# A change to a kernel

A Trainium2 kernel in raw Bass. Each change is traced through the code before it is run; then its result is given, and at the end why.

## The inputs

From the reference program:

~~~python
D_MODEL = 1024
BATCH = 1
SEQ = 512
DEPTH = 2
N_MEM = 256
D_FF = 2816
EPS = 1e-6
ROPE_THETA = 10000.0
GLA_HEADS = 4
GLA_DK = 64
GLA_DV = 128
GLA_RANK = 16
GLA_TAU = 16.0
GLA_CHUNK = 64
GLA_WIDTH = GLA_HEADS * GLA_DV
S5_GROUP = 16
S5_WIDTH = D_MODEL - GLA_WIDTH
S5_GROUPS = S5_WIDTH // S5_GROUP
S5_STATE = 64
S5_DT_MIN = 0.001
S5_DT_MAX = 0.1
ATT_HEADS = 8
ATT_KV_HEADS = 2
ATT_HEAD_DIM = D_MODEL // ATT_HEADS
IDX_HEADS = 8
IDX_DIM = 64
TOPK_MAX = 256
Q_BLOCK = 128
XA_HEADS = 4
XA_HEAD_DIM = D_MODEL // XA_HEADS
N_EVEN = (DEPTH + 1) // 2
N_ODD = DEPTH // 2
EV_SIZES = (GLA_HEADS * GLA_DK, GLA_HEADS * GLA_DK, GLA_WIDTH, GLA_WIDTH, GLA_RANK, S5_WIDTH)
OD_SIZES = (ATT_HEADS * ATT_HEAD_DIM, ATT_KV_HEADS * ATT_HEAD_DIM, ATT_KV_HEADS * ATT_HEAD_DIM,
            IDX_HEADS * IDX_DIM, IDX_DIM, IDX_HEADS)
EV_IN = sum(EV_SIZES)
OD_IN = sum(OD_SIZES)
kernel_name = "hybrid_gla_s5_dsa_macaron_memxattn"
~~~

The reference program's inputs, by name, type and shape:

~~~text
x: float32 [1, 512, 1024]
mem: float32 [1, 256, 1024]
positions: int32 [1, 512]
ffn1_norm: float32 [2, 1024]
ffn1_w_gate: float32 [2, 1024, 2816]
ffn1_w_up: float32 [2, 1024, 2816]
ffn1_w_down: float32 [2, 2816, 1024]
mix_norm: float32 [2, 1024]
ev_w_in: float32 [1, 1024, 2064]
ev_w_out: float32 [1, 1024, 1024]
gla_w_alpha: float32 [1, 16, 256]
gla_b_alpha: float32 [1, 256]
gla_norm: float32 [1, 128]
s5_lambda_re: float32 [1, 32, 64]
s5_lambda_im: float32 [1, 32, 64]
s5_log_dt: float32 [1, 32]
s5_B_re: float32 [1, 32, 64, 16]
s5_B_im: float32 [1, 32, 64, 16]
s5_C_re: float32 [1, 32, 16, 64]
s5_C_im: float32 [1, 32, 16, 64]
s5_D: float32 [1, 32, 16]
s5_w_glu: float32 [1, 512, 512]
s5_b_glu: float32 [1, 512]
od_w_in: float32 [1, 1024, 2120]
od_w_out: float32 [1, 1024, 1024]
xa_norm: float32 [2, 1024]
mem_norm: float32 [1024]
xa_wq: float32 [2, 1024, 1024]
xa_wk: float32 [2, 1024, 1024]
xa_wv: float32 [2, 1024, 1024]
xa_wo: float32 [2, 1024, 1024]
ffn2_norm: float32 [2, 1024]
ffn2_w_gate: float32 [2, 1024, 2816]
ffn2_w_up: float32 [2, 1024, 2816]
ffn2_w_down: float32 [2, 2816, 1024]
final_norm: float32 [1024]
~~~

## The kernel

This version passes the check below. Parts that the changes do not touch are left out, as marked.

~~~python
from contextlib import ExitStack
import numpy as np
import concourse.bass as bass
from concourse import mybir
F32 = mybir.dt.float32
F32R = mybir.dt.float32r
I32 = mybir.dt.int32
ALU = mybir.AluOpType
ACT = mybir.ActivationFunctionType
AX = mybir.AxisListType
P = 128
T = 512
D = 1024
KC = D // P
MEM = 256
FF = 2816
FC = FF // P
EPS = 1e-6
BLK = 1024
# ... lines 20 to 27 left out
QB = T // P
TOPK = 128
# ... lines 30 to 33 left out
TAKEN = -3.0e38
# ... lines 35 to 41 left out
def kv_block(l, t):
    return 275 + t if l else 83 + t + (2 if t >= 3 else 0)
# ... lines 44 to 61 left out
           ("n7", 8), ("h3", FC)]
BEFORE = {name: sum(n for _, n in _SPLITS[:i]) for i, (name, _) in enumerate(_SPLITS)}
X_LO_NORM = [BEFORE[f"n{i}"] for i in range(8)]
X_LO_HID = [BEFORE[f"h{i}"] for i in range(4)]
# ... lines 66 to 72 stand in the diff
V_GLAN = 80
V_BALPHA = 81
V_D = 83
V_BGLU = 87
# ... lines 77 to 92 left out
A_O = A_S + 4 * T
A_ODV = OD_TILES * T
A_SC = A_ODV + 2 * T
A_TAB = FC * T
A_POS = A_TAB + 4 * T
A_P = A_TAB + 4 * T
A_P1 = A_TAB
A_PT = 10 * T
A_XP = 8 * T
A_XPT = A_XP + 4 * T
def build_trunk(nc, xT, memT, pos, vecs, w_alpha, s5b, s5c, mats, mask, rows, stream, out):
    with ExitStack() as ctx:
        def sb(name, shape, dt=F32):
            return ctx.enter_context(nc.sbuf_tensor(name, shape, dt))
        sems = {}
        def S(name):
            if name not in sems:
                sems[name] = ctx.enter_context(nc.semaphore(name))
            return sems[name]
        ps = ctx.enter_context(nc.psum_tensor("ps", [P, 8, T], F32))
        h = sb("h", [P, KC, T])
        X = [sb(f"x{i}", [P, KC, 2, T], F32R) for i in range(2)]
        W = sb("w_split", [P, 2, 2, BLK], F32R)
# ... lines 116 to 130 left out
        col = sb("col", [P, 64])
# ... lines 132 to 138 left out
        KT = kv[:, 0:4 * T].rearrange("p (n m) -> p n m", m=MEM)
        VM = kv[:, 4 * T:8 * T].rearrange("p (t d) -> p t d", t=2)
        hid = ar[:, 0:FC * T].rearrange("p (k t) -> p k t", t=T)
        memX = X[0][:, 4:8, :, :].rearrange("p a b t -> p (a b t)").rearrange(
            "p (k s m) -> p k s m", k=KC, s=2)
        def area(at, n=T):
            return ar[:, at:at + n]
# ... lines 146 to 152 left out
        od_val = area(A_ODV, 2 * T).rearrange("p (t d) -> p t d", t=4)
# ... lines 154 to 158 left out
        def _(sp):
            def load(b, s, half):
                c = slice(half * HALF, (half + 1) * HALF)
                src = stream[b] if isinstance(b, int) else stream[bass.ds(b, 1)].rearrange("a p n -> p (a n)")
                sp.dma_start(raw[:, s, c], src[:, c]).then_inc(S(f"raw{s}{'ab'[half]}"), 16)
            def reload(b, s, half):
                sp.wait_ge(split_ready if half else S("half_split"), b - 1)
# ... lines 166 to 175 left out
            sp.dma_start(area(A_MEM, 4 * T).rearrange("p (k m) -> p k m", m=MEM), memT).then_inc(S("mem_in0"), 16)
# ... lines 177 to 188 left out
        def _(pool):
            def split(b, s, half, count, first=False):
                c = slice(half * HALF, (half + 1) * HALF)
                pool.wait_ge(S(f"raw{s}{'ab'[half]}"), count * 16)
                if not first:
                    pool.wait_ge(S("block_done") if half else S("half_done"), b - 1)
                    pool.tensor_tensor(gate[:, 0:1], gate[:, 1:2], gate[:, 1:2], ALU.add)
                pool.tensor_scalar(W[:, s, 0, c], raw[:, s, c], 1.0, 0.0, ALU.mult, ALU.add
                                   ).then_inc(S(f"w_hi{'ab'[half]}"), 1)
                pool.wait_ge(S(f"w_hi{'ab'[half]}"), b + 1)
                pool.tensor_tensor(W[:, s, 1, c], raw[:, s, c], W[:, s, 0, c].bitcast(F32), ALU.subtract
                                   ).then_inc(split_ready if half else S("half_split"), 1)
# ... lines 201 to 216 left out
        def _(pe):
            def mm3(dst, wh, wl, xh, xl, start, stop):
                pe.matmul(dst, wh, xh, start=start, stop=False)
                pe.matmul(dst, wh, xl, start=False, stop=False)
                return pe.matmul(dst, wl, xh, start=False, stop=stop)
# ... lines 222 to 231 left out
            def tile(b, t, x, free=None):
# ... lines 233 to 241 left out
                m.then_inc(S("block_done"), 1)
            def project(n, at, nt, x, free_sem, free_base, per, waits0, waits1, between=None):
# ... lines 244 to 246 left out
                for k in range(KC):
                    if k == KC // 2:
                        pe.wait_ge(split_ready, at + 2)
                    pe.wait_ge(S("x_lo"), X_LO_NORM[n] + k + 1)
                    for t in range(min(2, nt)):
# ... lines 252 to 254 left out
                        if k == KC - 1:
                            m.then_inc(S("block_done"), 1)
# ... lines 257 to 266 left out
                full, first = (nt - 4) // 4, 1
                if between is not None:
# ... lines 269 to 271 left out
                    first = 2
# ... lines 273 to 279 left out
            def ffn(f):
# ... lines 281 to 293 left out
                def down(b, slot, d4, lo, first):
                    pe.wait_ge(S("half_split"), b + 1)
                    pe.wait_ge(S("x_lo"), lo)
                    for i, nn in enumerate(DOWN_FIRST if first else range(8)):
# ... lines 298 to 300 left out
                        if first and nn == 0:
                            pe.wait_ge(S("std_ready"), n + 1)
                        if first and nn == 1:
                            pe.wait_ge(S("hid_done"), FC * (f + 1))
                        m = down_k(slot, d4, b, nn, first, False)
                    m.then_inc(S("block_done"), 1)
# ... lines 307 to 313 left out
                pe.wait_ge(S("x_lo"), lo0 + FC)
                for nn in range(8):
# ... lines 316 to 320 left out
                    if nn == 7:
                        m.then_inc(S("block_done"), 1)
                    m = down_k((dn + 21) % 2, 1, 0, nn, False, True)
                    m.then_inc(S("down_out") if nn < 7 else S("block_done"), 1)
            def out_proj(o, lo, n_prev_free):
# ... lines 326 to 328 left out
                for t in range(8):
# ... lines 330 to 332 left out
                    for k in range(KC):
# ... lines 334 to 336 left out
                        if t == 0:
                            pe.wait_ge(S("x_lo"), lo[k])
                        m = tile_k(BANKS[t % 4], (at + t) % 2, 0, k, k == 0, k == KC - 1)
                    m.then_inc(S("block_done"), 1)
                    if t >= 2:
                        ssq(n, t - 2)
            def memory_norm(l):
                for k in range(KC):
                    pe.wait_ge(S("msq_ready"), 8 * l + k + 1)
                    pe.matmul(ps[:, 1, 0:MEM], ones[:], sq[:, k % 2, 0:MEM], start=(k == 0), stop=(k == 7)
                              ).then_inc(S("mssq_done"), 1)
            def kv_tile(l, t, banks):
                b = kv_block(l, t)
                if t == 0:
# ... lines 351 to 379 stand in the diff
                b = at + q
                pe.wait_ge(S("half_split"), b + 1)
                for kk in range(per):
                    if kk == per // 2:
                        m.then_inc(S("half_done"), 1)
                        pe.wait_ge(split_ready, b + 1)
                    k = q * per + kk
                    for tt in range(4):
                        tc = slice(tt * P, (tt + 1) * P)
                        wc = slice(kk * width, (kk + 1) * width)
                        m = mm3(ps[:, BANKS[tt], 0:width], X[1][:, k, 0, tc], X[1][:, k, 1, tc],
                                W[:, b % 2, 0, wc], W[:, b % 2, 1, wc], k == 0, k == 7)
                m.then_inc(S("block_done"), 1)
# ... lines 393 to 407 left out
            def gla(fill):
                fill(3)
# ... lines 410 to 419 left out
                for c in range(NCH - 1):
                    if c >= 2:
                        pe.wait_ge(S("state"), 4 * (c - 1))
                    r = slice(64 * (c % 2), 64 * (c % 2) + 64)
# ... lines 424 to 428 left out
                    if c in (2, 5):
                        fill(1)
                pe.wait_ge(S("qdec"), 2)
                pe.wait_ge(S("kinv"), 2)
                def scores(hd):
                    p, r = hd // 2, slice(64 * (hd % 2), 64 * (hd % 2) + 64)
                    if hd >= 2:
                        pe.wait_ge(S("gscore"), hd - 1)
                    for tt in range(4):
                        tc = slice(tt * P, (tt + 1) * P)
                        m = pe.matmul(ps[:, 6 + hd % 2, tc], area(A_KINV + p * T)[r, tc], Pt[5 + p][r, tc],
                                      start=True, stop=True)
                    m.then_inc(S("gscore_mm"), 1)
# ... lines 442 to 468 left out
            def s5(fill):
# ... lines 470 to 493 left out
                for j in range(S5_TILES):
                    fill(j)
# ... lines 496 to 498 left out
            def glu():
                for n in range(4):
                    pe.wait_ge(S("half_split") if n % 2 == 0 else split_ready, GLU_AT + n // 2 + 1)
                    for k in range(4):
                        if n == 0:
                            pe.wait_ge(S("x_lo"), X_LO_Y + k + 1)
                        b = GLU_AT + n // 2
                        c = slice(((n % 2) * 4 + k) * P, ((n % 2) * 4 + k + 1) * P)
                        m = mm3(ps[:, GLU_BANKS[n], :], W[:, b % 2, 0, c], W[:, b % 2, 1, c],
                                X[1][:, k, 0, :], X[1][:, k, 1, :], k == 0, k == 3)
                    m.then_inc(S("half_done") if n % 2 == 0 else S("block_done"), 1)
            def rope(t):
                pe.wait_ge(S("proj_out"), OD_BASE + t + 1)
                if t == 0:
                    pe.wait_ge(S("kv_out"), 12)
# ... lines 514 to 523 left out
            def indexer(fill):
                pe.wait_ge(S("rope_done"), len(ROPE_TILES))
                pe.wait_ge(S("od_v"), 4)
                i = 0
                for qb in range(1, QB):
                    nk = (qb + 1) * P
                    for hd in range(IDX_HEADS):
                        r = slice(64 * (hd % 2), 64 * (hd % 2) + 64)
                        if i >= 4:
                            pe.wait_ge(S("relu"), i - 3)
                        pe.matmul(ps[:, BANKS[i % 4], 0:nk], Pt[10 + hd // 2][r, qb * P:(qb + 1) * P],
                                  Pt[14][r, 0:nk], start=True, stop=True).then_inc(S("logit_mm"), 1)
# ... lines 536 to 542 stand in the diff
                    if i == 0:
                        pe.wait_ge(S("relu"), 24)
                    else:
                        pe.wait_ge(S("att_s"), i)
                    for j in range(4):
                        m = pe.matmul(ps[:, 2 + j, 0:nk], Pt[4 * g + j][:, qb * P:(qb + 1) * P],
                                      Pt[8 + g][:, 0:nk], start=True, stop=True)
# ... lines 550 to 560 stand in the diff
                            pe.wait_ge(S("att_t"), nt - 1)
                        for j in range(4):
                            m = pe.transpose(ps[:, 6 + nt % 2, j * P:(j + 1) * P],
# ... lines 564 to 576 stand in the diff
                base, at = XQ_BASE[l], XQ_AT[l]
                def scores(hd):
                    pe.wait_ge(S("proj_out"), base + 2 * hd + 2)
                    if hd == 0:
                        pe.wait_ge(S("kv_out"), 12 * (l + 1))
                        pe.wait_ge(S("std_ready"), n + 1)
                    if hd >= 2:
                        pe.wait_ge(S("xa_p"), 4 * l + hd - 1)
                    for qb in range(QB):
                        for c in range(2):
                            m = pe.matmul(ps[:, XS_BANKS[hd % 2] + qb // 2, (qb % 2) * MEM:(qb % 2 + 1) * MEM],
                                          Pt[2 * hd + c][:, qb * P:(qb + 1) * P], KT[:, 2 * hd + c, :],
                                          start=(c == 0), stop=(c == 1))
                    m.then_inc(S("xa_mm"), 1)
                def turn(hd):
# ... lines 592 to 595 left out
                    for mc in range(2):
                        for qb in range(QB):
                            m = pe.transpose(ps[:, BANKS[2 + mc], qb * P:(qb + 1) * P],
                                             area(pb + qb * MEM)[:, mc * P:(mc + 1) * P], ident)
                        m.then_inc(S("xa_tr"), 1)
                def outputs(hd):
                    pe.wait_ge(S("xa_t"), 8 * l + 2 * hd + 2)
                    for dc in range(2):
                        if 1 <= hd <= 2:
                            pe.wait_ge(S("x_lo"), X_LO_XA[l] + 2 * (hd - 1) + dc + 1)
                        ch = 2 * hd + dc
                        for mc in range(2):
                            m = pe.matmul(ps[:, XO_BANKS[hd][dc], :], VM[:, mc, ch * P:(ch + 1) * P],
                                          area(A_XPT + (hd % 2) * 2 * T + mc * T), start=(mc == 0), stop=(mc == 1))
                        m.then_inc(S("xa_o"), 1)
                project(n, at, 4, 1, S("proj_out"), base, 1, waits0, waits1)
                for t in range(4, 8):
                    if t in (4, 6):
                        scores((t - 4) // 2)
# ... lines 615 to 617 left out
                scores(2)
                outputs(0)
                turn(1)
                scores(3)
# ... lines 622 to 625 left out
            def ev_fill(j):
# ... lines 627 to 629 left out
                elif j < 13:
# ... lines 631 to 633 left out
                else:
                    if j == 13:
                        pe.wait_ge(S("gla_v"), 4)
                    kv_tile(0, j - 13, KV_BANKS)
            kv_at = [3]
            def gla_fill(n):
                for _ in range(n):
                    if kv_at[0] < 16:
                        kv_tile(0, kv_at[0], KV_BANKS)
                        kv_at[0] += 1
# ... lines 644 to 664 left out
            rstd_columns(1)
            pe.wait_ge(S("proj_out"), OD_BASE + 16)
            for q in range(2):
                values(OD_V_AT, q, 2 * P)
            indexer_weights()
            kv_at[0] = 0
# ... lines 671 to 681 stand in the diff
            ffn(3)
            for k in range(KC):
                if k == 0:
                    pe.wait_ge(S("h_ready"), 8 * 7 + 1)
                ssq(8, k)
        @block.scalar
        def _(act):
            def hi(dst, src, count, **kw):
                act.activation(dst, src, ACT.Copy, **kw).then_inc(S("x_hi"), 1)
            def norm(n):
                to = NORM_TO[n] if n < 8 else None
                for k in range(KC):
# ... lines 694 to 701 left out
                    if to is not None:
                        if n in (1, 4, 5) and k >= 4:
                            f = {1: 0, 4: 1, 5: 2}[n]
                            act.wait_ge(S("block_done"), FFN_AT[f] + FFN_BLOCKS - (2 if k < 6 else 0))
                        hi(X[to][:, k, 0, :], h[:, k, :], 0, scale=gain(n, k))
# ... lines 707 to 716 left out
            def ffn(f, beside=None):
# ... lines 718 to 737 left out
                last = FC // 2 - 1
# ... lines 739 to 754 left out
                elif f == 2:
# ... lines 756 to 758 left out
                    with act.Fori(1, last) as i:
                        for s in range(2):
                            silu(i, s)
                else:
                    with act.Fori(0, last) as i:
# ... lines 764 to 766 left out
                def part(d, d4, used):
                    if used is not None:
                        act.wait_ge(S("block_done"), used)
                    ch = [6, 7, 4, 5][d4]
                    act.activation(X[xo][:, ch:ch + 1, 0, :], hid[:, d, :], ACT.Copy).then_inc(S("x_hi"), 1)
                for d in range(4):
                    act.wait_ge(S("hid_done"), FC * f + d + 1)
                    part(slice(d, d + 1), d, None)
                for s in range(2):
                    silu(last, s)
                if f == 0:
                    for s in range(2):
                        table(last, s)
# ... lines 780 to 785 left out
                for d in (20, 21):
                    part(slice(d, d + 1), d % 4, dn + d - 3)
            def memory(l):
                m = area(A_MEM, 4 * T).rearrange("p (k m) -> p k m", m=MEM)
                act.wait_ge(S(f"mem_in{l}"), 16)
                for k in range(KC):
                    if k >= 2:
                        act.wait_ge(S("mssq_done"), 8 * l + k - 1)
                    act.activation(sq[:, k % 2, 0:MEM], m[:, k, :], ACT.Square).then_inc(S("msq_ready"), 1)
                act.wait_ge(S("mssq_done"), 8 * l + 8)
                act.wait_ge(S("rstd_ready"), [1, 5][l])
                act.activation(std[:, 0:MEM], ps[:, 1, 0:MEM], ACT.Sqrt, bias=epsc[:, 0:1]
                               ).then_inc(S("mstd"), 1)
            def memory_split(l):
                m = area(A_MEM, 4 * T).rearrange("p (k m) -> p k m", m=MEM)
                act.wait_ge(S("mem_n"), 8 * l + 8)
                act.wait_ge(S("block_done"), FFN_AT[2 * l] + 2 * FC)
                for k in range(KC):
                    act.activation(memX[:, k, 0, :], m[:, k, :], ACT.Copy).then_inc(S("mem_hi"), 1)
# ... lines 805 to 816 stand in the diff
                    act.activation(sg[:, p, :], tu[:, p, :], ACT.Abs).then_inc(S("g_abs"), 1)
                act.wait_ge(S("g_abs"), 2)
                act.activation(sg[:, :, :], sg[:, :, :], ACT.Exp, scale=-1.0).then_inc(S("g_exp"), 1)
                act.wait_ge(S("g_exp"), 1)
                act.activation(sg[:, :, :], sg[:, :, :], ACT.Ln, bias=1.0).then_inc(S("g_ln"), 1)
                for p in range(2):
# ... lines 823 to 828 left out
                    act.activation(col[:, p * 8:p * 8 + 8], bc.rearrange("p (c i) -> p c i", i=64)[:, :, 63],
# ... lines 830 to 835 left out
            def gla(fill):
                fill(3)
                act.wait_ge(S("kend_tr"), 1)
                for p in range(2):
                    act.activation(kend_t[:, :, p, :], ps[:, 6 + p, :].rearrange("p (t f) -> p t f", t=4), ACT.Copy
                                   ).then_inc(S("kend_t"), 1)
                fill(3)
                for hd in range(4):
# ... lines 844 to 853 left out
                    hi(X[0][:, hd, 0, :], area(A_O + hd * T), 0)
                    fill(2)
# ... lines 856 to 870 left out
            def s5_begin():
                act.wait_ge(S("x_lo"), X_LO_HID[0] + FC)
# ... lines 873 to 879 left out
            def s5(fill):
                for j in range(S5_TILES):
                    fill(j)
# ... lines 883 to 891 left out
                for q in range(4):
                    hi(X[1][:, q, 0, :], Pt[q], 0)
            def glu():
                for n in range(4):
                    act.wait_ge(S("half_done") if n % 2 == 0 else S("block_done"), GLU_AT + n // 2 + 1)
# ... lines 897 to 900 left out
            def glu_split():
                act.wait_ge(S("glu_o"), 4)
                act.wait_ge(S("block_done"), kv_block(0, 15) + 1)
                for n in range(4):
                    hi(X[0][:, 4 + n, 0, :], Pt[n], 0)
# ... lines 906 to 914 left out
            def indexer(fill):
                for i in range(24):
                    nk = (i // 8 + 2) * P
                    if i % 8 == 5:
                        fill(1)
                    act.wait_ge(S("logit_mm"), i + 1)
# ... lines 921 to 927 stand in the diff
                    act.wait_ge(S("att_nm"), i + 1)
                    for j in range(4):
                        row = area(pb + j * T)[:, 0:(qb + 1) * P]
                        act.activation(row, row, ACT.Exp, bias=col[:, c + 4 + j:c + 5 + j],
# ... lines 932 to 949 stand in the diff
                    act.wait_ge(S("xa_nm"), 4 * l + hd + 1)
                    for qb in range(QB):
                        e = act.activation(area(pb + qb * MEM, MEM),
                                           ps[:, XS_BANKS[hd % 2] + qb // 2, (qb % 2) * MEM:(qb % 2 + 1) * MEM],
                                           ACT.Exp, scale=XA_DIM ** -0.5, bias=col[:, c + 4 + qb:c + 5 + qb],
                                           accum_out=col[:, c + 8 + qb:c + 9 + qb])
                    e.then_inc(S("xa_p"), 1)
                def copies(hd):
                    for mc in range(2):
                        act.wait_ge(S("xa_tr"), 8 * l + 2 * hd + mc + 1)
                        if hd >= 2:
                            act.wait_ge(S("xa_o"), 8 * l + 2 * hd - 2)
                        act.activation(area(A_XPT + (hd % 2) * 2 * T + mc * T), ps[:, BANKS[2 + mc], :], ACT.Copy
                                       ).then_inc(S("xa_t"), 1)
                def upper(hd):
                    for dc in range(2):
                        act.wait_ge(S("xa_o"), 8 * l + 2 * hd + dc + 1)
                        hi(X[0][:, 2 * hd + dc, 0, :], ps[:, XO_BANKS[hd][dc], :], 0)
                exps(0)
                exps(1)
                copies(0)
                exps(2)
                upper(0)
                copies(1)
                exps(3)
# ... lines 975 to 979 left out
            def fill(l, banks, n):
                for _ in range(n):
                    if kv_next[0] < 16:
                        kv_out(l, kv_next[0], banks)
                        kv_next[0] += 1
# ... lines 985 to 988 left out
            s5(lambda j: fill(0, KV_BANKS, 1) if j >= 14 else None)
            gla_decay()
            glu()
            gla(lambda n: fill(0, KV_BANKS, n))
            fill(0, KV_BANKS, 16)
# ... lines 994 to 997 left out
            ffn(1, tables)
            act.dma_start(area(A_MEM, 4 * T).rearrange("p (k m) -> p k m", m=MEM), memT).then_inc(S("mem_in1"), 16)
            norm(4)
# ... lines 1001 to 1009 stand in the diff
            ffn(3)
            norm(8)
            for k in range(KC):
# ... lines 1013 to 1016 left out
        def _(dve):
            step = [0]
            def chain(ins):
                step[0] += 1
                ins.then_inc(S("dve_step"), 1)
                dve.wait_ge(S("dve_step"), step[0])
            def lo_of(dst, src, hi_ap, count):
                dve.wait_ge(S("x_hi"), count)
                dve.tensor_tensor(dst, src, hi_ap.bitcast(F32), ALU.subtract).then_inc(S("x_lo"), 1)
            def norm(n, factor, mm_sem, mm_base, banks):
                to = NORM_TO[n] if n < 8 else None
                def lower(k):
                    if to is None:
                        return
                    dve.wait_ge(S("x_hi"), X_LO_NORM[n] + k + 1)
                    dve.scalar_tensor_tensor(X[to][:, k, 1, :], h[:, k, :], gain(n, k),
                                             X[to][:, k, 0, :].bitcast(F32), ALU.mult, ALU.subtract
                                             ).then_inc(S("x_lo"), 1)
                if n == 0:
                    for k in range(KC):
                        lower(k)
                else:
                    for k in range(KC):
                        if mm_sem is not None and k < 7:
                            dve.wait_ge(mm_sem, mm_base[0] + k + 1)
                        elif mm_sem is not None:
                            dve.wait_ge(S("block_done"), mm_base[1])
                        else:
                            dve.wait_ge(S("block_done"), mm_base[0] + k + 1)
                        dve.scalar_tensor_tensor(h[:, k, :], ps[:, banks[k], :], factor, h[:, k, :],
                                                 ALU.mult, ALU.add).then_inc(S("h_ready"), 1)
                        if k >= 1:
                            lower(k - 1)
                    lower(KC - 1)
# ... lines 1051 to 1057 left out
            def ffn(f, beside=None):
                at, xo = FFN_AT[f], 1 - NORM_TO[FFN_NORM[f]]
                def gate(i, s):
                    dve.wait_ge(S("block_done"), i * 4 + (at + 2 * s + 1))
                    dve.tensor_tensor(tg[:, s, :], ps[:, BANKS[2 * s], :], rstd[:], ALU.mult
                                      ).then_inc(S("gate_ready"), 1)
                    dve.wait_ge(S("block_done"), i * 4 + (at + 2 * s + 2))
# ... lines 1065 to 1072 left out
                last = FC // 2 - 1
# ... lines 1074 to 1102 left out
                def part(d, d4, count):
                    ch = [6, 7, 4, 5][d4]
                    dve.wait_ge(S("x_hi"), count)
                    dve.tensor_tensor(X[xo][:, ch:ch + 1, 1, :], hid[:, d, :],
                                      X[xo][:, ch:ch + 1, 0, :].bitcast(F32), ALU.subtract
                                      ).then_inc(S("x_lo"), 1)
# ... lines 1109 to 1125 left out
            def tile_out(at, t):
                dve.wait_ge(S("block_done"), at + t + 1)
# ... lines 1128 to 1133 left out
            def memory(l):
                m = area(A_MEM, 4 * T).rearrange("p (k m) -> p k m", m=MEM)
                dve.wait_ge(S("mstd"), l + 1)
                dve.reciprocal(std[:, MEM:T], std[:, 0:MEM]).then_inc(S("mrstd"), 1)
# ... lines 1138 to 1254 left out
            def gla():
# ... lines 1256 to 1279 left out
                for hd in range(4):
# ... lines 1281 to 1291 left out
                    dve.wait_ge(S("x_hi"), X_LO_GLA + hd + 1)
                    dve.wait_ge(S("gla_o"), hd + 1)
                    dve.tensor_tensor(X[0][:, hd, 1, :], o, X[0][:, hd, 0, :].bitcast(F32), ALU.subtract
                                      ).then_inc(S("x_lo"), 1)
# ... lines 1296 to 1309 left out
            def s5(fill):
# ... lines 1311 to 1365 left out
                for q in range(4):
                    lo_of(X[1][:, q, 1, :], Pt[q], X[1][:, q, 0, :], X_LO_Y + q + 1)
# ... lines 1368 to 1372 left out
            def glu_split():
                for n in range(4):
                    lo_of(X[0][:, 4 + n, 1, :], Pt[n], X[0][:, 4 + n, 0, :], X_LO_GLU + n + 1)
# ... lines 1376 to 1393 left out
            def indexer_weights():
                dve.wait_ge(S("wi_mm"), 1)
                dve.tensor_scalar(col[:, 32:64].rearrange("p (t i) -> p t i", i=8),
                                  ps[:, 1, :].rearrange("p (t n) -> p t n", n=P)[:, :, 0:8],
                                  (IDX_HEADS * IDX_DIM) ** -0.5, None, ALU.mult).then_inc(S("wi_ready"), 1)
                dve.wait_ge(S("wi_ready"), 1)
            def indexer():
                dve.wait_ge(S("rope_done"), len(ROPE_TILES))
                i = 0
                for qb in range(1, QB):
                    nk = (qb + 1) * P
                    sc = area(A_SC + qb * T)[:, 0:nk]
                    for hd in range(IDX_HEADS):
                        w = col[:, 32 + 8 * qb + hd:33 + 8 * qb + hd]
                        dve.wait_ge(S("relu"), i + 1)
                        if hd == 0:
                            ins = dve.tensor_scalar(sc, tg[:, i % 2, 0:nk], w, None, ALU.mult)
                        else:
                            ins = dve.scalar_tensor_tensor(sc, tg[:, i % 2, 0:nk], w, sc, ALU.mult, ALU.add)
                        ins.then_inc(S("idx_acc"), 1)
                        i += 1
# ... lines 1415 to 1427 stand in the diff
                    g, qb = UNITS[i]
                    nk = (qb + 1) * P
                    pb, c = (A_P if i % 2 == 0 else A_P1), 16 * (i % 2)
                    return g, qb, nk, c, area(pb, 4 * T).rearrange("p (j n) -> p j n", j=4)[:, :, 0:nk]
                def front(i):
                    g, qb, nk, c, pr = unit(i)
                    bias = area(A_SC + qb * T)[:, 0:nk].unsqueeze(1).to_broadcast([P, 4, nk])
                    dve.wait_ge(S("att_mm"), i + 1)
                    if i >= 2:
                        dve.wait_ge(S("att_tr"), UNIT_TR[i - 2])
                    dve.scalar_tensor_tensor(pr, ps[:, 2:6, 0:nk], ATT_DIM ** -0.5, bias, ALU.mult, ALU.add
                                             ).then_inc(S("att_s"), 1)
                    dve.wait_ge(S("att_s"), i + 1)
                    chain(dve.tensor_reduce(col[:, c:c + 4], pr, AX.X, ALU.max))
                    dve.tensor_scalar(col[:, c + 4:c + 8], col[:, c:c + 4], -1.0, None, ALU.mult
                                      ).then_inc(S("att_nm"), 1)
                def normalise(i):
                    g, qb, nk, c, pr = unit(i)
                    dve.wait_ge(S("att_e"), 4 * i + 4)
                    chain(dve.reciprocal(col[:, c + 12:c + 16], col[:, c + 8:c + 12]))
                    dve.tensor_tensor(pr, pr, col[:, c + 12:c + 16].unsqueeze(2).to_broadcast([P, 4, nk]), ALU.mult
                                      ).then_inc(S("att_p"), 1)
                def lower(i):
                    g, qb, nk, c, pr = unit(i)
# ... lines 1452 to 1468 stand in the diff
                    c = 16 * (hd % 2)
                    dve.wait_ge(S("xa_mm"), 4 * l + hd + 1)
                    b = XS_BANKS[hd % 2]
                    chain(dve.tensor_reduce(col[:, c:c + 4], ps[:, b:b + 2, :].rearrange("p a (b n) -> p (a b) n", b=2),
                                            AX.X, ALU.max))
                    dve.tensor_scalar(col[:, c + 4:c + 8], col[:, c:c + 4], -XA_DIM ** -0.5, None, ALU.mult
                                      ).then_inc(S("xa_nm"), 1)
                def normalise(hd):
                    c = 16 * (hd % 2)
                    pr = area(A_XP + (hd % 2) * 2 * T, 2 * T).rearrange("p (j n) -> p j n", j=4)
                    dve.wait_ge(S("xa_p"), 4 * l + hd + 1)
                    chain(dve.reciprocal(col[:, c + 12:c + 16], col[:, c + 8:c + 12]))
                    dve.tensor_tensor(pr, pr, col[:, c + 12:c + 16].unsqueeze(2).to_broadcast([P, 4, MEM]), ALU.mult
                                      ).then_inc(S("xa_pn"), 1)
                def lower(hd):
                    for dc in range(2):
                        lo_of(X[0][:, 2 * hd + dc, 1, :], ps[:, XO_BANKS[hd][dc], :], X[0][:, 2 * hd + dc, 0, :],
                              X_LO_XA[l] + 2 * hd + dc + 1)
                for t in range(8):
                    tile_out(at, t)
                    if t in (4, 6):
                        front((t - 4) // 2)
                normalise(0)
                front(2)
                normalise(1)
                lower(0)
                front(3)
                normalise(2)
                lower(1)
                normalise(3)
                lower(2)
                lower(3)
# ... lines 1501 to 1510 left out
            def ev_out(j):
                if 1 <= j <= 9:
                    tile_out(EV_AT, 3 + j)
                if j == 13:
                    dve.wait_ge(S("block_done"), EV_V_AT + 4)
                    for tt in range(4):
                        dve.tensor_scalar(val[:, tt, :], ps[:, BANKS[tt], :], col[:, 16 + tt:17 + tt], None, ALU.mult
# ... lines 1518 to 1535 left out
            rstd_columns(1)
            dve.wait_ge(S("block_done"), OD_V_AT + 2)
            for tt in range(4):
                dve.tensor_scalar(od_val[:, tt, :], ps[:, BANKS[tt], 0:2 * P], col[:, 16 + tt:17 + tt], None,
# ... lines 1540 to 1546 stand in the diff
            norm_after_out(7, 3)
            ffn(3)
            norm_after_ffn(8, 3)
            for k in range(KC):
# ... lines 1551 to 1555 left out
def rows_of(w, per):
    k, n = w.shape
    return w.reshape(k // P // per, per, P, n).transpose(0, 2, 1, 3)
def lay_out(inp):
# ... lines 1560 to 1568 left out
    def add(b):
        blocks.append(b.reshape(b.shape[0], P, BLK))
    def ffn(name, l):
        gate, up = wide(a[f"{name}_w_gate"][l]), wide(a[f"{name}_w_up"][l])
        add(np.stack([gate, up], axis=1).reshape(2 * FC, P, KC, P))
        down = rows_of(a[f"{name}_w_down"][l], 1).reshape(FC, P, 8, P)
        down[0] = down[0][:, DOWN_FIRST]
        add(down)
    def memory(l, glu=None):
        wk = wide(a["xa_wk"][l])
        if glu is not None:
            add(wk[:3])
            add(glu)
# ... lines 1582 to 1589 stand in the diff
    add(wide(np.concatenate([u, pad(al), q, k, r], axis=1)))
    add(rows_of(v, 2))
    memory(0, wide(a["s5_w_glu"][0]).reshape(2, 2, P, 4, P).transpose(0, 2, 1, 3, 4))
# ... lines 1593 to 1598 left out
    add(wide(np.concatenate([q, k, qi, ki, ki, pad(wi)], axis=1)))
    add(rows_of(v, 4))
# ... lines 1601 to 1619 left out
    for g in range(32):
        j, e = g // 2, g % 2
        p0 = 32 * (j % 4) + 16 * e
        for c, (b, cc) in enumerate((("s5_B_re", "s5_C_re"), ("s5_B_im", "s5_C_im"))):
# ... lines 1624 to 1627 left out
    for i, half in ((1, 64), (2, 32)):
        for m in range(P):
            low = m % (2 * half) < half
            mats[m + half if low else m - half, i, m] = -1.0 if low else 1.0
# ... lines 1632 to 1653 left out
~~~

## The check

Each version is built for the chip and then run in the instruction-level simulator with its race detector on. The run must end, and the outputs must be finite and agree with the reference within bounds. A version can fail by a data race, a semaphore race, a deadlock, NaN or inf, wrong values, a read of memory that it has not written, or a refusal by the build. The simulator fills memory that was never written with NaN and refuses most reads of bytes that still belong to an earlier tile.

## Change 1, to the kernel above

~~~diff
--- before.py
+++ after.py
@@ -66,7 +66,7 @@
 X_LO_GLA, X_LO_Y, X_LO_GLU, X_LO_ATT = (BEFORE[i] for i in ("gla", "y", "glu", "att"))
 X_LO_XA = [BEFORE["xa0"], BEFORE["xa1"]]
 ROPE_TILES = range(15)
-UNITS = [(g, qb) for g in range(2) for qb in range(QB)]
+UNITS = [(g, qb) for qb in (0, 3, 2, 1) for g in range(2)]
 UNIT_TR = [sum(qb + 1 for _, qb in UNITS[:i + 1]) for i in range(len(UNITS))]
 V_GAIN = 0
 V_MEMG = 72
@@ -351,29 +351,30 @@
                     pe.wait_ge(S("mem_lo"), 8 * l + 8)
                 pe.wait_ge(S("half_split"), b + 1)
                 if t < 8:
-                    if t >= 2:
-                        pe.wait_ge(S("kv_out"), 12 * l + t - 1)
+                    if t >= len(banks):
+                        pe.wait_ge(S("kv_out"), 12 * l + t + 1 - len(banks))
                     for k in range(KC):
                         if k == KC // 2:
                             m.then_inc(S("half_done"), 1)
                             pe.wait_ge(split_ready, b + 1)
                         c = slice(k * P, (k + 1) * P)
-                        m = mm3(ps[:, banks[t % 2], 0:MEM], W[:, b % 2, 0, c], W[:, b % 2, 1, c],
+                        m = mm3(ps[:, banks[t % len(banks)], 0:MEM], W[:, b % 2, 0, c], W[:, b % 2, 1, c],
                                 memX[:, k, 0, :], memX[:, k, 1, :], k == 0, k == 7)
                 else:
-                    half, q = (t - 8) // 4, t % 4
+                    quarter, q = (t - 8) // 2, t % 2
                     if q == 0:
-                        pe.wait_ge(S("kv_out"), 12 * l + 8 + 2 * half)
-                    for kk in range(2):
-                        if kk == 1:
+                        pe.wait_ge(S("kv_out"), 12 * l + 9 + quarter - len(banks))
+                    for kk in range(4):
+                        if kk == 2:
                             m.then_inc(S("half_done"), 1)
                             pe.wait_ge(split_ready, b + 1)
-                        k = 2 * q + kk
+                        k = 4 * q + kk
+                        wc = slice(kk * MEM, (kk + 1) * MEM)
                         for mt in range(2):
                             mc = slice(mt * P, (mt + 1) * P)
-                            wc = slice(kk * T, (kk + 1) * T)
-                            m = mm3(ps[:, banks[mt], :], memX[:, k, 0, mc], memX[:, k, 1, mc],
-                                    W[:, b % 2, 0, wc], W[:, b % 2, 1, wc], k == 0, k == 7)
+                            m = mm3(ps[:, banks[quarter % len(banks)], mt * MEM:(mt + 1) * MEM],
+                                    memX[:, k, 0, mc], memX[:, k, 1, mc],
+                                    W[:, b % 2, 0, wc], W[:, b % 2, 1, wc], k == 0 and mt == 0, k == 7 and mt == 1)
                 m.then_inc(S("block_done"), 1)
             def values(at, q, width):
                 per = BLK // width
@@ -536,7 +537,7 @@
                         i += 1
                         if hd == 3:
                             fill(1)
-            def attention():
+            def attention(fill):
                 def scores(i):
                     g, qb = UNITS[i]
                     nk = (qb + 1) * P
@@ -550,11 +551,12 @@
                     m.then_inc(S("att_mm"), 1)
                 nt = 0
                 scores(0)
-                scores(1)
+                fill(2)
                 for i, (g, qb) in enumerate(UNITS):
+                    if i + 1 < len(UNITS):
+                        scores(i + 1)
+                    fill(1)
                     pe.wait_ge(S("att_p"), i + 1)
-                    if i == 0:
-                        pe.wait_ge(S("kv_out"), 24)
                     pb = A_P if i % 2 == 0 else A_P1
                     for kc in range(qb + 1):
                         if nt >= 2:
@@ -564,13 +566,13 @@
                                              area(pb + j * T)[:, kc * P:(kc + 1) * P], ident)
                         m.then_inc(S("att_tr"), 1)
                         nt += 1
-                    if i + 2 < len(UNITS):
-                        scores(i + 2)
-                    if i >= 2:
-                        pe.wait_ge(S("x_lo"), X_LO_ATT + i - 1)
+                    if i < 6:
+                        fill(1)
+                    if i >= 1:
+                        pe.wait_ge(S("x_lo"), X_LO_ATT + i)
                     pe.wait_ge(S("att_t"), nt)
                     for kc in range(qb + 1):
-                        m = pe.matmul(ps[:, i % 2, :], od_val[:, kc, g * P:(g + 1) * P],
+                        m = pe.matmul(ps[:, 0, :], od_val[:, kc, g * P:(g + 1) * P],
                                       area(A_PT + kc * T), start=(kc == 0), stop=(kc == qb))
                     m.then_inc(S("att_o"), 1)
             def cross(l, n, waits0, waits1):
@@ -671,11 +673,10 @@
             def od_fill(n):
                 for _ in range(n):
                     if kv_at[0] < 16:
-                        kv_tile(1, kv_at[0], [6, 7])
+                        kv_tile(1, kv_at[0], [1])
                         kv_at[0] += 1
             indexer(od_fill)
-            od_fill(16)
-            attention()
+            attention(od_fill)
             out_proj(2, [X_LO_ATT + 8] * 8, [(S("att_s"), 8)])
             cross(1, 6, [(S("h_ready"), 46), (S("x_lo"), X_LO_ATT + 8)], [(S("h_ready"), 48)])
             out_proj(3, [X_LO_XA[1] + max(k + 1, 6) for k in range(8)], [])
@@ -805,12 +806,13 @@
             def kv_out(l, t, banks):
                 act.wait_ge(S("block_done"), kv_block(l, t) + 1)
                 if t < 8:
-                    act.activation(KT[:, t, :], ps[:, banks[t % 2], 0:MEM], ACT.Copy).then_inc(S("kv_out"), 1)
-                elif t % 4 == 3:
-                    half = (t - 8) // 4
-                    for mt in range(2):
-                        act.activation(VM[:, mt, half * T:(half + 1) * T], ps[:, banks[mt], :], ACT.Copy
-                                       ).then_inc(S("kv_out"), 1)
+                    act.activation(KT[:, t, :], ps[:, banks[t % len(banks)], 0:MEM], ACT.Copy
+                                   ).then_inc(S("kv_out"), 1)
+                elif t % 2 == 1:
+                    quarter = (t - 8) // 2
+                    act.activation(VM[:, :, quarter * MEM:(quarter + 1) * MEM],
+                                   ps[:, banks[quarter % len(banks)], :].rearrange("p (m d) -> p m d", m=2), ACT.Copy
+                                   ).then_inc(S("kv_out"), 1)
             def gla_decay():
                 for p in range(2):
                     act.wait_ge(S("zb_ready"), p + 1)
@@ -921,7 +923,7 @@
                     if i >= 2:
                         act.wait_ge(S("idx_acc"), i - 1)
                     act.activation(tg[:, i % 2, 0:nk], ps[:, BANKS[i % 4], 0:nk], ACT.Relu).then_inc(S("relu"), 1)
-            def attention():
+            def attention(fill):
                 def exps(i):
                     g, qb = UNITS[i]
                     pb, c = (A_P if i % 2 == 0 else A_P1), 16 * (i % 2)
@@ -932,18 +934,24 @@
                                        accum_out=col[:, c + 8 + j:c + 9 + j]).then_inc(S("att_e"), 1)
                 nt = 0
                 exps(0)
+                fill(2)
                 for i, (g, qb) in enumerate(UNITS):
-                    if i + 1 < len(UNITS):
-                        exps(i + 1)
+                    fill(1)
+                    if i == 6:
+                        exps(7)
                     for kc in range(qb + 1):
                         act.wait_ge(S("att_tr"), nt + 1)
                         if i >= 1 and kc == 0:
                             act.wait_ge(S("att_o"), i)
                         act.activation(area(A_PT + kc * T), ps[:, 6 + nt % 2, :], ACT.Copy).then_inc(S("att_t"), 1)
                         nt += 1
+                    if i < 6:
+                        fill(1)
                     act.wait_ge(S("att_o"), i + 1)
                     hi(X[0][:, 4 * g:4 * g + 4, 0, qb * P:(qb + 1) * P],
-                       ps[:, i % 2, :].rearrange("p (j q) -> p j q", j=4), 0)
+                       ps[:, 0, :].rearrange("p (j q) -> p j q", j=4), 0)
+                    if i < 6:
+                        exps(i + 1)
             def cross(l):
                 def exps(hd):
                     pb, c = A_XP + (hd % 2) * 2 * T, 16 * (hd % 2)
@@ -1001,9 +1009,8 @@
             ffn(2, lambda: memory_split(1))
             norm(5)
             kv_next[0] = 0
-            indexer(lambda n: fill(1, [6, 7], n))
-            fill(1, [6, 7], 16)
-            attention()
+            indexer(lambda n: fill(1, [1], n))
+            attention(lambda n: fill(1, [1], n))
             norm(6)
             cross(1)
             norm(7)
@@ -1415,13 +1422,13 @@
                         dve.wait_ge(S("idx_acc"), i)
                     chain(dve.tensor_tensor(sc[:, qb * P:nk], sc[:, qb * P:nk], cmask, ALU.add))
                 chain(dve.tensor_copy(area(A_SC)[:, 0:P], cmask))
-            def topk():
-                for qb in range(1, QB):
-                    nk = (qb + 1) * P
-                    sc = area(A_SC + qb * T)[:, 0:nk]
-                    for _ in range(TOPK // 8):
-                        chain(dve.max(col[:, 20:28], sc))
-                        chain(dve.match_replace(sc, col[:, 20:28], sc, TAKEN))
+            def topk(qb, first, last):
+                nk = (qb + 1) * P
+                sc = area(A_SC + qb * T)[:, 0:nk]
+                for _ in range(first, last):
+                    chain(dve.max(col[:, 32:40], sc))
+                    chain(dve.match_replace(sc, col[:, 32:40], sc, TAKEN))
+                if last == TOPK // 8:
                     chain(dve.tensor_scalar(sc, sc, TAKEN / 2, MASKED, ALU.is_gt, ALU.mult))
             def attention():
                 def unit(i):
@@ -1452,17 +1459,28 @@
                     dve.wait_ge(S("x_hi"), X_LO_ATT + i + 1)
                     qc = slice(qb * P, (qb + 1) * P)
                     dve.tensor_tensor(X[0][:, 4 * g:4 * g + 4, 1, qc],
-                                      ps[:, i % 2, :].rearrange("p (j q) -> p j q", j=4),
+                                      ps[:, 0, :].rearrange("p (j q) -> p j q", j=4),
                                       X[0][:, 4 * g:4 * g + 4, 0, qc].bitcast(F32), ALU.subtract
                                       ).then_inc(S("x_lo"), 1)
                 front(0)
-                for i in range(len(UNITS)):
-                    if i + 1 < len(UNITS):
-                        front(i + 1)
+                for pair, qb in enumerate((3, 2, 1)):
+                    i = 2 * pair
+                    topk(qb, 0, 5)
                     normalise(i)
                     if i >= 1:
                         lower(i - 1)
-                lower(len(UNITS) - 1)
+                    front(i + 1)
+                    topk(qb, 5, 10)
+                    normalise(i + 1)
+                    lower(i)
+                    topk(qb, 10, 16)
+                    front(i + 2)
+                lower(5)
+                front(7)
+                normalise(6)
+                normalise(7)
+                lower(6)
+                lower(7)
             def cross(l):
                 at, base = XQ_AT[l], 0
                 def front(hd):
@@ -1540,7 +1558,6 @@
                                   ALU.mult).then_inc(S("od_v"), 1)
             indexer_weights()
             indexer()
-            topk()
             attention()
             norm_after_out(6, 2)
             cross(1)
@@ -1582,8 +1599,8 @@
             wk = wk[3:]
         add(wk)
         wv = a["xa_wv"][l]
-        for half in range(2):
-            add(rows_of(wv[:, half * T:(half + 1) * T], 2))
+        for quarter in range(4):
+            add(rows_of(wv[:, quarter * MEM:(quarter + 1) * MEM], 4))
     ev, od = a["ev_w_in"][0], a["od_w_in"][0]
     q, k, v, r, al, u = np.split(ev, np.cumsum([256, 256, 512, 512, 16]), axis=1)
     ffn("ffn1", 0)
~~~

### Trace

1. Hunks in order.
- `UNITS` becomes (0,0),(1,0),(0,3),(1,3),(0,2),(1,2),(0,1),(1,1). `UNIT_TR` becomes 1,2,6,10,13,16,18,20.
- PE `kv_tile`: rotation over `len(banks)`, and V in four quarters that put both `mt` halves in one bank.
- PE `attention(fill)`: kv tiles interleaved, `kv_out` 24 wait removed, scores one unit ahead, output always in bank 0.
- PE `od_fill`: bank `[1]`; the `od_fill(16)` before attention is removed.
- ACT `kv_out`, `attention(fill)` and calls: matching changes, with `exps(i + 1)` after `hi`.
- DVE `topk` in slices with scratch `col[:, 32:40]`, interleaved in `attention`; `lower` reads bank 0; the separate `topk()` call is gone.
- `lay_out`: `xa_wv` in four quarters of 256 columns, four k per group.

2. V tiles and layout. `rows_of(w, 4)` on a 1024x256 quarter gives two blocks, each with four k of 256 columns. The PE uses `k = 4 * q + kk` and `wc = kk * MEM`, which agrees. Tile 8 is quarter 0, q 0; tile 15 is quarter 3, q 1. ACT increments `kv_out` at odd t, so 8 + 4 = 12 per layer, as `12 * (l + 1)` expects. With two banks, quarter 0 waits for 7 (tile 6 left `banks[0]`) and quarter 1 for 8. With one bank, quarter 0 waits for 8 and quarter 3 for 11. These match the banks.

3. Is the shared accumulation bank sound? Start is `k == 0 and mt == 0`. The Trainium skill's PSUM page says a first matmul clears the bits of the whole bank in its quadrants, and later writes overwrite where bits are clear. So mt 1 at k 0 overwrites its own columns and then accumulates. Correct.

4. `topk` scratch. Unit statistics use `col` 0..31. The indexer weights read are `32 + 8 * qb + hd` with qb at least 1, that is 40..63. Columns 32:40 are weights of qb 0, never used. `topk(3)` finishes before `front(2)`, `topk(2)` before `front(4)`, `topk(1)` before `front(6)`. Closed by that order on one engine with `chain`.

5. Deadlock walk. DVE `front(0)`, five slices, `normalise(0)` waits `att_e` 4, from ACT `exps(0)`. `front(1)` waits `att_mm` 2: PE `scores(1)` needs `att_s` 1 only. ACT `exps(1)` follows `att_o` 1, which needs `att_p` 1 and `att_t` 1; all available. Middle: `front(4)` needs `att_mm` 5 and `att_tr` 6; PE reaches `scores(4)` in trip 3 after `att_o` 3, whose `x_lo` +2 came from `lower(1)`, earlier on DVE. Last: `front(7)` needs `att_mm` 8, sent in trip 6; `exps(7)` runs at i 6 before the copies; `lower(6)` gives `x_lo` +7 for trip 7. No cycle appears.

6. Bank 0. Output i+1 overwrites what `hi(i)` and `lower(i)` read; the PE waits for `X_LO_ATT + i` before unit i's output, so `lower(i - 1)` is over. Safe.

7. Where do the interleaved kv tiles read? `memX = X[0][:, 4:8, :, :]...`, flattened to k, s, m. Channel 4 + a, half b, column t is k = 2a + b, s = t // 256, m = t % 256. Attention writes `X[0][:, 4 * g:4 * g + 4, 0, qb * P:(qb + 1) * P]`. For g = 1 that is channels 4..7: the very bytes of `memX`. The old code issued all sixteen tiles before attention and waited for `kv_out` 24 before the first unit's transposes. Both are gone, so the tile count decides.

8. PE count: the indexer issues one tile at `hd == 3` for qb 1, 2, 3: tiles 0..2. `fill(2)`: 3, 4. Unit 0: 5 and 6. Unit 1: 7 and 8. Unit 2: 9 and 10. Unit 3: 11, 12. Unit 4: 13, 14. Unit 5: 15. Unit 1 is (1,0). After `att_o` 2, ACT runs `hi(X[0][:, 4:8, 0, 0:128], ...)`, overwriting `memX` s = 0, m 0..127 for even k. Tiles 9..15, all V tiles, still read those bytes: `memX[:, k, 0, mc]` with mt 0.

9. Does anything order that write against tile 9? After `att_o` 2 the PE does `scores(3)`, waiting `att_s` 3, from `front(2)`. On DVE `front(2)` comes after `lower(0)`, which waits for x_hi +1 only; `hi` of unit 1 is x_hi +2, awaited by `lower(1)`, which lies after `normalise(2)`. Tile 9 is q 1, with no `kv_out` wait; its waits are `half_split` and `split_ready`, from Pool, whose shown waits are on the raw DMA, its own increments and PE counts. So nothing makes the PE read in tile 9 wait for the ACT write, and nothing makes the write wait for the read. The two are unordered accesses to `X[0]`. Tile 10 follows `att_p` 3, issued before `lower(1)`; that DVE write to channels 4..7, half 1 (odd k) is also unordered with its reads. Later tiles then read attention output in place of memory, so V would be wrong on any schedule.

10. Bank 1 in the indexer. DVE `indexer_weights` reads `ps[:, 1, :]` after `wi_mm`, issued after its `od_v` increments. The PE indexer waits `rope_done` and `od_v` 4, then four logit matmuls without a `relu` wait (`if i >= 4`), then tile 0 into bank 1. No printed PE wait is on `wi_ready`; the PE half of `indexer_weights` is left out and might hold one. On the printed lines this is a second possible race, possibly met earlier, with the same outcome.

11. Remaining places. P buffers: `front(i)` waits `UNIT_TR[i - 2]`, which follows the new order. kv uses bank 1 while attention uses 0, 2..5, 6 and 7, so no clash there.

12. Weighing: the `memX` overlap is certain in the code order, and unordered at its first read after the overwrite. A race detector should report it during the run, before outputs are compared; without that report the values would be wrong. The forecast is a data race on `X[0]` channels 4..7 (or bank 1 just before), with wrong values the alternative.

Verdict before the run: it fails with a data race (chance of passing: 3 in 100).

### Result

The version failed with a data race.

~~~text
PsumBankConflict: PSUM bank conflict (core 0): PE WRITE(ps) and the earlier DVE READ(ps) both use PSUM bank 1, partitions 0-31, and nothing orders them: the earlier instruction is DVE instruction #1006 and engine PE is only synchronized with DVE instructions through #1005.
Prior Instruction I-9927 : DVE TensorScalarPtr wait:S[wi_mm]>=1 out=[dt.float32@col_set+32:[[64, 128], [1, 32]]] in=[dt.float32@ps_set+512:[[4096, 128], [128, 4], [1, 8]], 0.04419417382415922] op0=AluOpType.mult reverse0=False op1=AluOpType.bypass reverse1=False apply_transpose=False is_tensor_scalar_addr=False is_scalar_tensor_tensor=False is_tensor_tensor_scan=False negate_second_output=False  update:S[wi_ready]++1
Current Instruction I-4758 :  PE Matmult wait:S[half_split]>=276 out=[dt.float32@ps_set+512:[[4096, 128], [1, 256]]] in=[dt.float32r@x0_set+4096:[[8192, 128], [1, 256]], dt.float32r@w_split_set+2048:[[4096, 128], [1, 128]]] start_tensor_calc=True stop_tensor_calc=False tile_size=(128, 128) tile_position=(0, 0) 
~~~

## Trying a fix

Step 10's second race: DVE #1006 reads bank 1 and increments `wi_ready`; PE, synchronised through #1005, starts tile 0 (`half_split` 276, block 275). PE must wait for `wi_ready`. Steps 7 to 9 hold: all sixteen tiles must finish before `hi` of unit 1, hence `fill(9)`.

~~~diff
--- before.py
+++ after.py
@@ -526,4 +526,5 @@
                 pe.wait_ge(S("rope_done"), len(ROPE_TILES))
                 pe.wait_ge(S("od_v"), 4)
+                pe.wait_ge(S("wi_ready"), 1)
                 i = 0
                 for qb in range(1, QB):
@@ -552,5 +553,5 @@
                 nt = 0
                 scores(0)
-                fill(2)
+                fill(9)
                 for i, (g, qb) in enumerate(UNITS):
                     if i + 1 < len(UNITS):
@@ -935,5 +936,5 @@
                 nt = 0
                 exps(0)
-                fill(2)
+                fill(9)
                 for i, (g, qb) in enumerate(UNITS):
                     fill(1)
~~~

`wi_ready` orders the bank 1 read before tile 0 and needs nothing later from the PE. Tiles now run 3 + 9, then two in unit 0 and two in unit 1: sixteen. ACT waits for tile 15's `block_done` before `hi` of unit 1, and `lower(1)` follows that. PE and ACT fill counts still match, so no cycle appears. The remaining risk is a hidden conflict in left-out lines or later buffer use. Chance of passing: 84 in 100.

The patched version passed the check.

The pass confirms the two edits together, the wait on `wi_ready` and `fill(9)`. No run reported `X[0]`. The patch cures both faults in the code (it was not run on a chip). It holds the first four logit matmuls too, though only tile 0 needs `wi_ready`; the wait could stand before that tile. Units 2 to 5 lose their tiles, while 12 to 15 stay interleaved. More tiles in the indexer's fills would be another place.

## Why change 1 failed

Two engines' accesses to one PSUM bank and partitions need an order between them; the message states that rule. Before the change the banks `[6, 7]` kept the layer-1 tiles off the weights' bank.

On a chip the Trainium skill's PSUM page says such an overlap raises `PSUM_COLLISION` and readers mostly get wrong data; a late read would also find overwritten weights. Whether the timing overlaps there is not run.

The trace in hindsight. The forecast of a data race was right. Step 10 found the reported pair; it rested on the left-out PE half of `indexer_weights`, and the message settles that no wait there ordered the read. Step 12 put `X[0]` first and bank 1 as "just before"; the run stopped at bank 1. Steps 7 to 10 were the deciding ones, and they hold.

The `X[0]` fault of steps 7 to 9 was never reported by a run. The printed code supports it, and more strongly than a missing order: tile 10 waits for `kv_out` 21, which ACT gives after `hi` of unit 1. In the patched version ACT passes tile 15's `block_done` before that `hi`, so the fault is gone there.

To carry over. When a change moves PSUM tiles to another bank, list the earlier accesses to that bank, reads and writes, by other engines. Check that the first new write is ordered, directly or through other waits, after the last of them on each engine: an increment made by that access or by a later compute instruction of its engine serves, one made by an earlier instruction does not. When it moves work past a wait, also check which buffers that wait protected.
